# A change to a kernel

A Trainium2 kernel in raw Bass. Each change is traced through the code before it is run; then its result is given, and at the end why.

## The inputs

From the reference program:

~~~python
D_MODEL = 1024
BATCH = 1
SEQ = 128
DEPTH = 2
DEC_BATCH = 1
DEC_SEQ = 256
PAST_LEN = 128
GRID_W = 64
N_EVEN = (DEPTH + 1) // 2
N_ODD = DEPTH // 2
ROPE_THETA = 10000.0
Q_BLOCK = 128
EPS = 1e-6
DN_ALPHA = (2 * DEPTH) ** 0.25
DN_BETA = (8 * DEPTH) ** -0.25
H_A = 4
D_A = 64
H_B = 8
B_NOPE = 64
B_ROPE = 32
B_V = 64
B_QRANK = 256
B_KVRANK = 128
H_C = 8
G_C = 2
D_C = 64
H_D = 8
D_D = 64
NA_ROWS = 8
NA_COLS = 16
PEER_HEADS = 8
PEER_KEYS = 128
PEER_EXPERTS = PEER_KEYS * PEER_KEYS
PEER_DKEY = 256
PEER_TOPK = 16
PEER_CHUNK = 128
EVEN_SIZES = (H_A * 2 * D_A, H_A * 2 * D_A, H_A * 2 * D_A, B_QRANK, B_KVRANK, B_ROPE)
ODD_SIZES = (H_C * D_C, G_C * D_C, G_C * D_C, H_D * D_D, H_D * D_D, H_D * D_D)
EVEN_IN = 3 * H_A * 2 * D_A + B_QRANK + B_KVRANK + B_ROPE
ODD_IN = H_C * D_C + 2 * G_C * D_C + 3 * H_D * D_D
EVEN_MIX = H_A * 2 * D_A + H_B * B_V
ODD_MIX = H_C * D_C + H_D * D_D
kernel_name = 'hybrid_diffusion_prefix_step'
~~~

The reference program's inputs, by name, type and shape:

~~~text
x_prompt: float32 [1, 128, 1024]
x_sample: float32 [1, 256, 1024]
cache_a_k: float32 [1, 1, 128, 4, 2, 64]
cache_a_v: float32 [1, 1, 128, 4, 128]
cache_b_ckv: float32 [1, 1, 128, 128]
cache_b_kr: float32 [1, 1, 128, 32]
cache_c_k: float32 [1, 1, 128, 2, 64]
cache_c_v: float32 [1, 1, 128, 2, 64]
cache_d_k: float32 [1, 1, 128, 8, 64]
cache_d_v: float32 [1, 1, 128, 8, 64]
c: float32 [1, 1024]
c_ctx: float32 [1024]
w_mod: float32 [2, 1024, 6144]
b_mod: float32 [2, 6144]
ln1_g: float32 [2, 1024]
ln1_b: float32 [2, 1024]
ln2_g: float32 [2, 1024]
ln2_b: float32 [2, 1024]
ev_w_in: float32 [1, 1024, 1952]
ev_lam_q1: float32 [1, 64]
ev_lam_k1: float32 [1, 64]
ev_lam_q2: float32 [1, 64]
ev_lam_k2: float32 [1, 64]
ev_g_sub: float32 [1, 128]
ev_g_cq: float32 [1, 256]
ev_w_uq: float32 [1, 256, 768]
ev_g_ckv: float32 [1, 128]
ev_w_ukv: float32 [1, 128, 1024]
ev_w_out: float32 [1, 1024, 1024]
od_w_in: float32 [1, 1024, 2304]
od_g_qn: float32 [1, 64]
od_g_kn: float32 [1, 64]
od_rpb: float32 [1, 8, 15, 31]
od_w_out: float32 [1, 1024, 1024]
pk_w_q: float32 [2, 1024, 2048]
pk_k1: float32 [2, 128, 128]
pk_k2: float32 [2, 128, 128]
pk_u: float32 [2, 16384, 1024]
pk_v: float32 [2, 16384, 1024]
~~~

## The kernel

This version passes the check below. Parts that the changes do not touch are left out, as marked.

~~~python
from contextlib import ExitStack
import concourse.bass as bass
from concourse import mybir
F32 = mybir.dt.float32
U32 = mybir.dt.uint32
F32R = mybir.dt.float32r
F16 = mybir.dt.float16
ALU = mybir.AluOpType
ACT = mybir.ActivationFunctionType
AX = mybir.AxisListType
P = 128
D = 1024
KC = D // P
NT = 3
TOK = NT * P
# ... lines 16 to 20 left out
RING = 4
HEADS = 8
TOPK = 16
KEYS = 128
STOK = TOK - P
QUARTER = 32
PIECE = 8
PIECES = STOK // PIECE
SPILL = 64
# ... lines 30 to 35 left out
GLS = 4
# ... lines 37 to 41 left out
MODS = LAYERS * 6 * KC
# ... lines 43 to 56 left out
A_KT = A_QT + 8 * TOK
A_P = A_KT + 8 * 512
A_PT = A_P + 2 * TOK
A_TMP = A_PT + 2 * TOK
A_TAB = A_TMP + 2048
A_MROW = A_TAB + T_N
A_N = A_MROW + 2 * 512
A_BIAS, A_SC = A_QR, A_QR + 4096
SLAB = 44096
Q_G = SLAB - KEYS * STOK
S_HI = 29760
Q_S = Q_G
Q_V = Q_S + NT * 16 * 128
Q_I = Q_V + NT * 16 * 16
Q_IF = Q_I + NT * 16 * 16
Q_TV = Q_IF + NT * 16 * 16
Q_TP = Q_TV + NT * 128
Q_AB = Q_TP + NT * 128
Q_ABF = Q_AB + 2 * NT * 128
Q_EQ = Q_ABF + 2 * NT * 128
Q_ID = Q_EQ + 2048
Q_QS = Q_ID + 3 * NT * 128
Q_W32 = Q_QS
Q_KEYS = Q_QS + 2 * TOK
assert Q_KEYS + 2 * KEYS <= A_TAB and A_N <= S_HI
OA_N = KEYS * PIECE // 2
Q_HFS = 0
Q_HP = Q_HFS + KC * STOK
Q_GL = Q_HP + D
Q_SEL = Q_GL + GLS * STOK
Q_ROWS = Q_SEL + 5 * P
Q_HFP = Q_ROWS
Q_OA = Q_ROWS
Q_OB = Q_OA + 4 * OA_N
Q_IOT = Q_OB + 2 * OA_N
Q_IOE = Q_IOT + OA_N
Q_IT = Q_IOE + KEYS // 2
Q_SW = Q_IT + 2 * STOK
Q_RING = Q_G - ROWS * D
assert Q_SW + STOK <= Q_RING + FULL * D and Q_ROWS <= Q_RING
# ... lines 97 to 102 stand in the diff
    **dict.fromkeys(("gt_ps", "gt_evicted"), [4, 4, 4, 4]),
    **dict.fromkeys(("h_act", "h_dve", "xhi_act", "xlo_dve", "xlo_pool"), [3, 3, 3, 3]),
    **dict.fromkeys(("var", "std", "factors", "centred"), [3, 3, 3, 3]),
    **dict.fromkeys(("qk_ps",), [8, 16, 5, 8]),
    **dict.fromkeys(("qkT_dve",), [4, 8, 3, 4]),
    **dict.fromkeys(("qkT_act",), [4, 8, 2, 4]),
    **dict.fromkeys(("sc_ps", "p_ready", "pT_ready", "pT_ps", "o_ps", "o_ready", "mx"), [24, 24, 24, 24]),
# ... lines 110 to 115 stand in the diff
    **dict.fromkeys(("s_ps", "qs_ready"), [16, 16]),
    **dict.fromkeys(("s_ready",), [12, 12]),
    **dict.fromkeys(("pr_evicted",), [12, 15]),
    **dict.fromkeys(("o_turned", "oT_hi", "oT_ready"), [6, 6]),
    **dict.fromkeys(("it_ready", "pick_ps"), [3, 3]),
    **dict.fromkeys(("picked",), [1, 1]),
    **dict.fromkeys(("tv_ready", "tv_exp"), [2, 2]),
}
def since(name, n):
    return sum(SIGNALS[name][:n])
def build(nc, a):
    ctx = ExitStack()
    with ctx:
        sems = {}
        def sem(name):
            if name not in sems:
                sems[name] = ctx.enter_context(nc.semaphore(name))
            return sems[name]
        def sb(name, n):
            return ctx.enter_context(nc.sbuf_tensor(name, [P, n], F32))
        ring = sb("ring", RING * 1024)
        slab_at = nc.sbuf_base
        arena = sb("arena", SLAB)
        X = sb("x", 3 * D)
        def sbr(name, n):
            return ctx.enter_context(nc.sbuf_tensor(name, [P, n], F32R))
        def in_slab(name, first, n):
            return nc.alloc_sbuf_tensor_at(name, [P, n], F32R, offset=slab_at + 4 * first)
        ring_hi, ring_lo = (in_slab(name, S_HI + RING * 1024 * i, RING * 1024) for i, name in
# ... lines 145 to 150 stand in the diff
        bmod = sb("bmod", MODS)
        cT = sb("cT", 16)
        lncol = sb("lncol", 64)
        cs = sb("cs", KC * 32)
        pick = sb("pick", 2)
        stat = sb("stat", 3 * 12)
        mv = sb("mv", 6)
        rstd = sb("rstd", 3)
        nmean = sb("nmean", 3)
        nm = sb("nm", 24)
        nms = sb("nms", 24)
        rs = sb("rs", 24)
        rr = sb("rr", 24)
        lam = sb("lam", 6)
        ss = sb("ss", 32)
        ss2 = sb("ss2", 32)
        ps = ctx.enter_context(nc.psum_tensor("ps", [P, 8, 512], F32))
        def ar(off, n):
            return arena[:, off:off + n]
        uq_w, ukv_w, ckvT = ar(A_KT, 1536), ar(A_KT + 1536, 1024), ar(A_KT + 2560, 512)
        cqT = ar(A_P, 2 * TOK)
        ident = const[:, C_ID:C_ID + 128]
        iota = const[:, C_IOTA:C_IOTA + 128]
        ones = const[:, C_ONES:C_ONES + 128]
        Xv = X[:, :].rearrange("p (t d) -> p t d", t=NT)
# ... lines 176 to 181 stand in the diff
            return HFS[:, k:kn, P * t - P:P * t] if t else HFP[:, k:kn, :]
        xh = x_hi[:, :].rearrange("p (k t) -> p k t", k=KC)
        xl = x_lo[:, :].rearrange("p (k t) -> p k t", k=KC)
        modv = mod[:, :].rearrange("p (c l j k) -> p l j k c", c=2, l=LAYERS, j=6)
        def gate_room(n):
            return ar(Q_GT if n % 2 else A_GT, 2 * D).rearrange("p (c d) -> p c d", c=2)
        def norm_room(n):
            return ar(Q_LN if n % 2 else A_LN, 2 * D)
        def diag_room(n, c):
            return work_room(n) if c == 0 else ar(Q_DIAG if n % 2 else A_DIAG, D)
        def work_room(n):
            return ar(Q_WORK if n % 2 else A_WORK, D)
        def f32(x):
            return x.bitcast(F32)
        slot = [ring[:, n * 1024:(n + 1) * 1024] for n in range(RING)]
        slot_hi = [ring_hi[:, n * 1024:(n + 1) * 1024] for n in range(RING)]
        slot_lo = [ring_lo[:, n * 1024:(n + 1) * 1024] for n in range(RING)]
        GL = ar(Q_GL, GLS * STOK).rearrange("p (s t) -> p s t", s=GLS)
        SW = ar(Q_SW, STOK)
        HP = ar(Q_HP, D)
        HSEL, GATEP, WSEL = (ar(Q_SEL + P * i, P) for i in range(3))
        ROWU, ROWV = (ar(Q_SEL + P * i, P).bitcast(U32) for i in (3, 4))
        row = [ar(Q_RING + D * i, D) for i in range(ROWS)]
        OA = ar(Q_OA, 4 * OA_N).bitcast(F16).rearrange("p (b j e t) -> p b j e t", b=2, j=2, e=KEYS)
        OB = ar(Q_OB, 2 * OA_N).bitcast(F16).rearrange("p (b t e) -> p b t e", b=2, t=PIECE)
        IOE = ar(Q_IOE, KEYS // 2).bitcast(F16)
        G = ar(Q_G, KEYS * STOK).rearrange("p (e t) -> p e t", e=KEYS)
        PR = ar(A_PR, 3 * 2304).rearrange("p (t n) -> p t n", t=NT)
        QR = ar(A_QR, 3 * 768).rearrange("p (t n) -> p t n", t=NT)
        KR = ar(A_KR, 4 * 768).rearrange("p (b h n) -> p b h n", b=4, h=8)
        VR = ar(A_VR, 4 * 512).rearrange("p (b n) -> p b n", b=4)
        CA = ar(A_CA, 1024).rearrange("p (j n) -> p j n", j=2)
        CB = ar(A_CB, 256)
        QT = ar(A_QT, 8 * TOK).rearrange("p (j t) -> p j t", j=8)
        KT = ar(A_KT, 8 * 512).rearrange("p (j t) -> p j t", j=8)
        PB = ar(A_P, 2 * TOK).rearrange("p (j t) -> p j t", j=2)
        PT = ar(A_PT, 2 * TOK).rearrange("p (j t) -> p j t", j=2)
        TAB = ar(A_TAB, T_N)
        def out_rows(l, t, c, n):
            if c < 512:
# ... lines 222 to 225 left out
        IOT = ar(Q_IOT, OA_N).bitcast(F16).rearrange("p (e t) -> p e t", e=KEYS)
        IT16 = ar(Q_IT, 2 * STOK).bitcast(F16).rearrange("p (q t) -> p q t", q=4)
        MROW = ar(A_MROW, 1024).rearrange("p (i n) -> p i n", i=2)
        ktab = ar(Q_KEYS, 2 * KEYS)
        lq = lambda j: ar(A_TMP + 256 + 64 * j, 64)
        start, size, total = {}, {}, 0
        for l in range(LAYERS):
            for stage, chunks in ((("in", l), 4 * -(-IN_W[l] // 512)),
                                  *((m, 4 * MOD_STAGES[m][1]) for m in (("mod_b", "mod_c"), ("mod_d",))[l]),
                                  (("out", l), 8), (("q", l), 16), (("uv", l), 2 * KEYS)):
                start[stage], size[stage] = total, chunks
                total += chunks
        def turn_of(c):
            return c // RING + 1
        raw = set()
        for l in range(LAYERS):
            c0 = start["uv", l]
            raw.update(range(c0, c0 + 2 * KEYS))
# ... lines 244 to 251 left out
        def u_chunk(l, b):
            c0 = start["uv", l]
            return c0 + b if b < SPILL else c0 + 128 if b == SPILL else c0 + 129 + 2 * (b - SPILL - 1)
        def v_chunk(l, b):
            c0 = start["uv", l]
            return c0 + SPILL + (b + GLS) % SPILL if b < SPILL else c0 + 255 if b == KEYS - 1 else c0 + 130 + 2 * (b - SPILL)
# ... lines 258 to 261 left out
        MIDDLE = [(b - GLS) % SPILL for b in range(SPILL)]
# ... lines 263 to 267 left out
        def wait_loaded(engine, c):
            engine.wait_ge(loaded(c % RING), 16 * turn_of(c))
# ... lines 270 to 280 left out
        def used(pos):
            return sem(f"slot_used{pos}")
# ... lines 283 to 328 left out
        gl_dram = nc.dram_tensor("gelu_half", (SPILL, P, STOK), F32, kind="Internal").ap()
        block = ctx.enter_context(nc.Block())
        @block.sync
        def _(sp):
            def load(c, src):
# ... lines 334 to 336 left out
                elif c - RING in raw:
                    sp.wait_ge(used(pos), turn_of(c - RING))
                else:
                    sp.wait_ge(lo_done(pos), split_turn(c - RING))
                sp.dma_start(slot[pos], src).then_inc(loaded(pos), 16)
# ... lines 342 to 353 left out
            for l in range(LAYERS):
# ... lines 355 to 369 left out
                def fetch(b):
                    sp.wait_ge(sem(f"gl_stored{b % GLS}"), 16 * (SPILL // GLS - 1) * (l + 1))
                    sp.dma_start(GL[:, b % GLS, :], gl_dram[b]).then_inc(sem(f"gl_loaded{b % GLS}"), 16)
                src_of = {u_chunk(l, b): u[b] for b in range(KEYS)}
                src_of.update({v_chunk(l, b): v[b] for b in range(KEYS)})
# ... lines 375 to 377 left out
                for b in range(SPILL):
                    load(c0 + b + RING, src_of[c0 + b + RING])
                    if b < SPILL - GLS:
                        store(b)
                for i in range(SPILL):
                    load(c0 + SPILL + RING + i, src_of[c0 + SPILL + RING + i])
                    if i < SPILL - GLS:
                        fetch(MIDDLE[i + GLS])
# ... lines 386 to 388 left out
        def _(pool):
# ... lines 390 to 401 left out
            def low(c):
                pos = c % RING
                pool.wait_ge(hi_done(pos), split_turn(c))
                pool.tensor_tensor(slot_lo[pos], slot[pos], f32(slot_hi[pos]), ALU.subtract
# ... lines 406 to 412 left out
            def features(n):
                for t in range(NT):
                    pool.wait_ge(sem("xhi_act"), since("xhi_act", n) + t + 1)
                    r = slice(P * t, P * t + P)
                    pool.tensor_tensor(xl[:, XLO:, r], modulated(n, XLO, KC, t), f32(xh[:, XLO:, r]), ALU.subtract
# ... lines 418 to 423 left out
            def last_bias(t):
                pool.wait_ge(sem("scaled"), t + 1)
                pool.tensor_tensor(Xv[:, t, :], Xv[:, t, :], norm_room(3)[:, D:2 * D], ALU.add
                                   ).then_inc(sem("y_ready"), 1)
            def gather(l, r):
                at = row_slot[r]
                if at in row_slot[:r]:
                    last = max(i for i in range(r) if row_slot[i] == at)
# ... lines 432 to 434 left out
                pool.indirect_dma_start(row[at], None, table, bass.IndirectOffsetOnAxis(where[:, k:k + 1], axis=0)
                                        ).then_inc(sem(f"row_in{at}"), 16)
            def experts(l):
                c0 = start["uv", l]
                pool.wait_ge(sem("p_rows"), l + 1)
                for r in range(2 * P):
                    if r == EARLY_DOTS:
                        pool.wait_ge(sem("g_ps"), since("g_ps", l) + PIECES)
                    if r == 200:
                        pool.wait_ge(sem("w_ready"), since("w_ready", l) + QUARTER)
                        norm_rows(2 * l + 1)
                    gather(l, r)
                split(c0 + 2 * KEYS, c0 + 2 * KEYS + RING)
# ... lines 448 to 501 left out
        def _(pe):
            mm = pe.matmul
            pe.wait_ge(sem("silu_ready"), 1)
            def parts(out, x, y, first, last, check=False):
                mm(out, x[0], y[0], start=first, stop=False, skip_group_check=check)
                mm(out, x[0], y[1], start=False, stop=False, skip_group_check=check)
                return mm(out, x[1], y[0], start=False, stop=last, skip_group_check=check)
# ... lines 509 to 517 left out
            def mod_products(g, n, w):
                for j in range(4):
                    k = 4 * (n % 2) + j
                    r = slice(256 * (n // 2), 256 * (n // 2) + 256)
# ... lines 522 to 544 left out
            def mod_chunk(stage, n):
# ... lines 546 to 550 left out
                mod_products(g, q, slot[c % RING]).then_inc(used(c % RING), 1)
# ... lines 552 to 555 left out
            def project(stage, width, columns, between=None):
                groups = (width + 511) // 512
                def share(g, q, t):
                    n = in_width(stage[1], g) if stage[0] == "in" else 512
                    pos = (start[stage] + 4 * g + q) % RING
                    r = slice(P * t, P * t + P)
                    for k in range(2):
                        w = slice(512 * k, 512 * k + n)
                        ins = parts(ps[:, t + 3 * (g % 2), 0:n], (xh[:, 2 * q + k, r], xl[:, 2 * q + k, r]),
                                    (slot_hi[pos][:, w], slot_lo[pos][:, w]), q == 0 and k == 0, q == 3 and k == 1)
                    return ins
                for g in range(groups):
# ... lines 568 to 571 left out
                    if g == 0 and stage[0] == "in":
                        for tiles in ((0, 1), (2,)):
                            for q in range(4):
# ... lines 575 to 580 left out
                                if t == NT - 1:
                                    ins.then_inc(used((c + q) % RING), 1)
                    elif g < groups - 1:
                        for q in range(4):
# ... lines 585 to 591 left out
                            ins.then_inc(used((c + q) % RING), 1)
                    else:
                        for t in range(NT):
                            bank_free(t)
                            for q in range(4):
# ... lines 597 to 599 left out
                                if t == NT - 1:
                                    ins.then_inc(used((c + q) % RING), 1)
# ... lines 602 to 608 left out
            def columns_of(c, out, first=0):
                pos = c % RING
                pe.wait_ge(lo_done(pos), split_turn(c))
                for k in range(KC):
                    r = slice(P * k, P * k + P)
                    ins = parts(out, (slot_hi[pos][:, r], slot_lo[pos][:, r]), (xh[:, k, first:], xl[:, k, first:]),
                                k == 0, k == KC - 1)
                ins.then_inc(used(pos), 1)
# ... lines 617 to 704 left out
                    ins.then_inc(sem("hp_ps"), 1)
            def retrieve(l):
                pe.wait_ge(sem("keys_in"), 16 * (l + 1))
                for c in range(17):
                    if c < 16:
                        if c >= 2:
                            pe.wait_ge(sem("qs_ready"), since("qs_ready", l) + c - 1)
                        columns_of(start["q", l] + c, ps[:, 6 + c % 2, 0:TOK])
                    if c >= 1:
                        m = c - 1
                        pe.wait_ge(sem("qs_ready"), since("qs_ready", l) + m + 1)
                        if m == 4:
                            pe.wait_ge(sem("hp_ready"), since("hp_ready", l) + 2)
                        if m % 4 == 0 and m >= 8:
                            pe.wait_ge(sem("s_ready"), since("s_ready", l) + NT * (m // 4 - 1))
                        for t in range(NT):
                            ins = mm(ps[:, t + 3 * (m // 4 % 2), P * (m % 4):P * (m % 4) + P],
                                     ar(Q_QS, 2 * TOK)[:, TOK * (m % 2) + P * t:TOK * (m % 2) + P * t + P],
                                     ktab[:, KEYS * (m % 2):KEYS * (m % 2) + KEYS], start=True, stop=True)
                        ins.then_inc(sem("s_ps"), 1)
            def picks(l):
                pe.wait_ge(sem("s_ready"), since("s_ready", l) + 12)
                pe.wait_ge(sem("picked"), since("picked", l) + 1)
                for q in range(3):
                    for t in range(1, NT):
                        ins = pe.transpose(ps[:, 3 + q, P * t - P:P * t],
                                           ar(Q_ID, 9 * 128)[:, 128 * (NT * q + t):128 * (NT * q + t) + 128], ident)
                    ins.then_inc(sem("pick_ps"), 1)
            def experts(l):
                at = {name: since(name, l) for name in ("gelu", "w_ready", "g_ready", "oh_ready")}
                def build(p):
                    pe.wait_ge(sem("oh_ready"), at["oh_ready"] + p + 1)
                    if p >= 2:
                        pe.wait_ge(sem("g_ready"), at["g_ready"] + p - 1)
                    for t in range(PIECE):
                        for j in range(2):
                            ins = mm(ps[:, 2 * (p % 2) + t // 4, P * (t % 4):P * (t % 4) + P], OA[:, p % 2, j, :, t],
                                     OB[:, p % 2, t, :], start=(j == 0), stop=(j == 1))
                    ins.then_inc(sem("g_ps"), 1)
                def hidden(b):
# ... lines 745 to 750 stand in the diff
                                 start=(k == 0), stop=(k == KC - 1))
                    ins.then_inc(used(c % RING), 1)
                def outer(b):
                    c = v_chunk(l, b)
                    wait_loaded(pe, c)
                    pe.wait_ge(sem("w_ready"), at["w_ready"] + (b + 1 if b >= SPILL else MIDDLE.index(b) + 1))
                    for t in range(1, NT):
                        for q in range(2):
                            ins = mm(ps[:, t + 3 * q, :], GL[:, b % GLS, P * t - P:P * t],
                                     slot[c % RING][:, 512 * q:512 * q + 512], start=(b == MIDDLE[0]), stop=(b == KEYS - 1),
                                     skip_group_check=True)
                    ins.then_inc(used(c % RING), 1)
                for b in range(PLAIN):
                    hidden(b)
                picks(l)
                for b in range(PLAIN, SPILL):
                    hidden(b)
                    for p in pieces_of(b):
                        build(p)
                pe.wait_ge(sem("it_ready"), since("it_ready", l) + 3)
                pe.wait_ge(sem("g_ready"), at["g_ready"] + PIECES)
                for b in MIDDLE:
                    outer(b)
                hidden(SPILL)
                for b in range(SPILL, KEYS):
                    if b + 1 < KEYS:
                        hidden(b + 1)
                    m = b - KEYS + 4
                    if m >= 0:
                        if m:
                            pe.wait_ge(sem("gt_evicted"), since("gt_evicted", 2 * l + 1) + m)
                        gate(2 * l + 1, m // 2, m % 2, 0)
                    outer(b)
            for l in range(LAYERS):
                n = 2 * l
                if l:
                    turn("h_turned", lambda t, c: Xv[:, t, c:c + P], lambda t: wait_centred(n - 1, t))
                project(("in", l), IN_W[l], lambda t: wait_h(n, t))
                if l == 0:
                    for m in range(4):
# ... lines 791 to 815 left out
                project(("out", l), D, lambda t: pe.wait_ge(sem("oT_ready"), since("oT_ready", l) + 2 * t + 2),
# ... lines 817 to 823 left out
        def _(act):
            fn = act.activation
            act.wait_ge(sem("cT_in"), 16)
            csv = cs[:, :].rearrange("p (k r) -> p k r", k=KC)[:, :, 0:2]
            ctv = cT[:, :].rearrange("p (k c) -> p k c", k=KC)
            act.wait_ge(sem("pad_set"), 1)
            fn(csv, ctv, ACT.Exp, scale=-1.0).then_inc(sem("silu_exp"), 1)
            def mod_rows(g):
                if g >= 2:
                    act.wait_ge(sem("mod_turned"), g - 1)
                fn(MROW[:, g % 2, :], ps[:, 6 + g % 2, :], ACT.Copy).then_inc(sem("mod_rows"), 1)
# ... lines 835 to 838 left out
            fn(lam[:, 2:4], lam[:, 0:2], ACT.Exp).then_inc(sem("lam_exp"), 1)
            def high(c):
                pos = c % RING
                wait_loaded(act, c)
                fn(slot_hi[pos], slot[pos], ACT.Copy).then_inc(hi_done(pos), 1)
            def done(c):
                act.wait_ge(used(c % RING), turn_of(c))
# ... lines 846 to 856 left out
            def feature_half(n, t):
                l, w = n // 2, n % 2
                act.wait_ge(sem("h_turned"), since("h_turned", n) + 2 * t + 2)
                for k in range(4, KC):
                    ins = fn(modulated(n, k, k + 1, t)[:, 0, :], ps[:, t + 3, P * k - 512:P * k - 512 + P], ACT.Identity,
# ... lines 862 to 864 left out
            def feature_high(n, t):
                act.wait_ge(sem("h_act"), since("h_act", n) + t + 1)
                act.wait_ge(sem("h_dve"), since("h_dve", n) + t + 1)
                fn(xh[:, :, P * t:P * t + P], modulated(n, 0, KC, t), ACT.Copy).then_inc(sem("xhi_act"), 1)
            def gate_row(n, m, bank):
                act.wait_ge(sem("gt_ps"), since("gt_ps", n) + m + 1)
                fn(gate_room(n)[:, m // 2, 512 * (m % 2):512 * (m % 2) + 512], ps[:, bank, :], ACT.Copy
                   ).then_inc(sem("gt_evicted"), 1)
            def attention(l, g, mods=None):
                d, nq, nk, _, scale = group(l, g)
                for n in range(1, nq + nk, 2):
                    act.wait_ge(sem("qk_ps"), since("qk_ps", 2 * l + g) + n + 1)
                    if n < nq:
                        fn(QT[0:d, n, :], ps[0:d, 6 + n % 2, 0:TOK], ACT.Copy).then_inc(sem("qkT_act"), 1)
# ... lines 879 to 881 left out
                    else:
                        fn(KT[0:d, n - nq, :], ps[0:d, 6 + n % 2, :], ACT.Copy).then_inc(sem("qkT_act"), 1)
                biased = l == 1 and g == 1
                for n in range(PAIRS + 1):
                    if n < PAIRS:
                        for i in (2 * n, 2 * n + 1):
# ... lines 888 to 891 left out
                                act.wait_ge(sem("pT_ps"), since("pT_ps", 2 * l + g) + i - 1)
                            in_sb = biased and t > 0
                            src = SC[:, i % 2, 0:kn] if in_sb else ps[:, i % 2, 0:kn]
                            fn(PB[:, i % 2, 0:kn], src, ACT.Exp, bias=nms[:, i:i + 1], scale=1.0 if in_sb else scale,
                               accum_out=rs[:, i:i + 1]).then_inc(sem("p_ready"), 1)
                    if n:
                        for m in (2 * n - 2, 2 * n - 1):
                            j, t = job(l, g, m)
                            kn = P if t == 0 else TOK
                            act.wait_ge(sem("pT_ps"), since("pT_ps", 2 * l + g) + m + 1)
                            if m >= 2:
                                act.wait_ge(sem("o_ps"), since("o_ps", 2 * l + g) + m - 1)
                            fn(PT[:, m % 2, 0:kn], ps[:, 2 + m % 2, 0:kn], ACT.Copy).then_inc(sem("pT_ready"), 1)
                            if mods:
                                mod_done(mods[0], mods[1] + m)
                    if (l, g) == (0, 1) and n == 5:
                        root(ss2[:, 0:12], ss[:, 0:12], 1 / 128, "sub_ss", "sub_root", NT)
            def root(dst, src, scale, wait, done, pieces=1):
                act.wait_ge(sem(wait), pieces)
                fn(dst, src, ACT.Sqrt, scale=scale, bias=epsc).then_inc(sem(done), 1)
            def queries(l):
                for q in range(2):
                    act.wait_ge(sem("hp_ps"), since("hp_ps", l) + q + 1)
                    fn(HP[:, 512 * q:512 * q + 512], ps[:, 4 + q, :], ACT.Copy).then_inc(sem("hp_ready"), 1)
                for c in range(17):
                    if c < 16:
                        g = start["q", l] + c
                        act.wait_ge(used(g % RING), turn_of(g))
                        if c >= 2:
                            act.wait_ge(sem("s_ps"), since("s_ps", l) + c - 1)
                        fn(ar(Q_QS, 2 * TOK)[:, TOK * (c % 2):TOK * (c % 2) + TOK], ps[:, 6 + c % 2, 0:TOK],
                           ACT.Copy).then_inc(sem("qs_ready"), 1)
                        done(g)
                    if c >= 1 and c % 4 == 0:
                        cg = c // 4 - 1
                        act.wait_ge(sem("s_ps"), since("s_ps", l) + 4 * cg + 4)
                        for t in range(NT):
                            o = Q_S + t * 2048 + 512 * cg
                            fn(ar(o, 512), ps[:, t + 3 * (cg % 2), :], ACT.Copy
                               ).then_inc(sem("s_ready"), 1)
# ... lines 932 to 939 stand in the diff
                        c = start["uv", l] + 2 * SPILL - GLS + b - SPILL if b < SPILL + GLS else v_chunk(l, b - GLS)
                        act.wait_ge(used(c % RING), turn_of(c))
                    fn(GL[:, b % GLS, :], ps[:, 6 + b % 2, 0:STOK], ACT.Gelu).then_inc(sem("gelu"), 1)
                def part(p):
                    act.wait_ge(sem("g_ps"), at["g_ps"] + p + 1)
                    for h in range(2):
                        col = PIECE * p + 4 * h
                        ins = fn(G[:, :, col:col + 4],
                                 ps[:, 2 * (p % 2) + h, :].rearrange("p (t e) -> p e t", t=4), ACT.Copy)
                    ins.then_inc(sem("g_ready"), 1)
                def exponents(i, first, n):
                    act.wait_ge(sem("tv_ready"), since("tv_ready", l) + i + 1)
                    fn(ar(Q_TV + first, n), ar(Q_TV + first, n), ACT.Exp).then_inc(sem("tv_exp"), 1)
                for b in range(SPILL):
                    gelu(b)
                    if b == 12:
                        exponents(0, 0, P)
                    if b == 29:
                        exponents(1, P, STOK)
                    if b == PLAIN - 1:
                        for q in range(3):
                            act.wait_ge(sem("pick_ps"), since("pick_ps", l) + q + 1)
                            fn(IT16[:, q, :] if q < 2 else SW, ps[:, 3 + q, 0:STOK], ACT.Copy,
                               scale=1.0 if q < 2 else G_SCALE).then_inc(sem("it_ready"), 1)
# ... lines 964 to 972 stand in the diff
                        act.wait_ge(sem("p_dots"), l + 1)
                        fn(WSEL, HSEL, ACT.Gelu).then_inc(sem("p_gelu"), 1)
                    m = b - KEYS + 4
                    if m >= 0:
                        gate_row(2 * l + 1, m, 0)
                for c in range(start["uv", l] + 2 * KEYS - RING, start["uv", l] + 2 * KEYS - 2):
                    done(c)
            epsc = lam[:, 5:6]
            def deviation(n, t):
                act.wait_ge(sem("var"), since("var", n) + t + 1)
                fn(rstd[:, t:t + 1], mv[:, 2 * t + 1:2 * t + 2], ACT.Sqrt, bias=epsc).then_inc(sem("std"), 1)
            def normalize(n, t):
                deviation(n, t)
                act.wait_ge(sem("factors"), since("factors", n) + t + 1)
                fn(Xv[:, t, :], Xv[:, t, :], ACT.Identity, scale=rstd[:, t:t + 1], bias=nmean[:, t:t + 1]
                   ).then_inc(sem("centred"), 1)
            high(0)
            wait_features(0)
            feature_half(0, 0)
            feature_half(0, 1)
            feature_high(0, 0)
            high(1)
            feature_high(0, 1)
            feature_half(0, 2)
            feature_high(0, 2)
            high(2)
            high(3)
            for l in range(LAYERS):
                n = 2 * l
                for g in range((IN_W[l] + 511) // 512):
                    w = in_width(l, g)
                    last = g == (IN_W[l] + 511) // 512 - 1
                    if not last:
                        for q in range(4):
                            done(start["in", l] + 4 * g + q)
                    if l == 0 and g == 1:
                        root(ss2[:, 0:3], ss[:, 0:3], 1 / 256, "cq_ss", "cq_root")
                        root(ss2[:, 3:6], ss[:, 3:6], 1 / 128, "ckv_ss", "ckv_root")
                    for t in range(NT):
                        if last and t < NT - 1:
                            act.wait_ge(sem("rows_ps"), since("rows_ps", n) + t + 1)
                        elif last:
                            c = start["in", l] + 4 * g + 3
                            act.wait_ge(used(c % RING), turn_of(c))
                        fn(PR[:, t, 512 * g:512 * g + w], ps[:, t + 3 * (g % 2), 0:w], ACT.Copy
# ... lines 1018 to 1023 left out
                if l == 0:
                    for m in range(4):
                        mod_done("mod_b", m)
                    for k in range(2):
                        act.wait_ge(sem("c_ps"), k + 1)
                        fn(cqT[:, TOK * k:TOK * k + TOK], ps[:, k, 0:TOK], ACT.Copy).then_inc(sem("cT_ready"), 1)
                    act.wait_ge(sem("c_ps"), 3)
                    fn(ckvT[:, :], ps[:, 2, :], ACT.Copy).then_inc(sem("cT_ready"), 1)
                    m = 0
                    for t in range(NT):
                        for q in range(2):
                            act.wait_ge(sem("up_ps"), m + 1)
                            w = 512 - 256 * q
                            fn(QR[:, t, 512 * q:512 * q + w], ps[:, 4 + m % 4, 0:w], ACT.Copy
                               ).then_inc(sem("up_ready"), 1)
                            m += 1
                    for b in range(4):
                        for q in range(2):
                            act.wait_ge(sem("up_ps"), m + 1)
                            kv = ps[:, 4 + m % 4, :].rearrange("p (h j n) -> p h j n", h=4, j=2)
                            fn(KR[:, b, 4 * q:4 * q + 4, 0:64], kv[:, :, 0, :], ACT.Copy)
                            fn(VR[:, b, 256 * q:256 * q + 256].rearrange("p (h n) -> p h n", h=4), kv[:, :, 1, :],
                               ACT.Copy).then_inc(sem("up_ready"), 1)
# ... lines 1047 to 1052 left out
                for b in range(6):
                    act.wait_ge(sem("o_turned"), since("o_turned", l) + b + 1)
                    t, q = b // 2, b % 2
                    fn(xh[:, 4 * q:4 * q + 4, P * t:P * t + P], ps[:, t + 3 * q, :].rearrange("p (k n) -> p k n", k=4),
                       ACT.Copy).then_inc(sem("oT_hi"), 1)
# ... lines 1058 to 1079 left out
                if l == 0:
                    done(start["uv", l] + 2 * KEYS - 2)
                    wait_features(n + 2)
                    feature_half(n + 2, 0)
                    done(start["uv", l] + 2 * KEYS - 1)
# ... lines 1085 to 1095 left out
        def _(dve):
# ... lines 1097 to 1105 left out
            csv = cs[:, :].rearrange("p (k r) -> p k r", k=KC)[:, :, 0:2]
            ctv = cT[:, :].rearrange("p (k c) -> p k c", k=KC)
# ... lines 1108 to 1114 left out
            for at in range(KC, MODS, 3 * KC):
                link(ts(bmod[:, at:at + KC], bmod[:, at:at + KC], 1.0, None, ALU.add))
# ... lines 1117 to 1129 left out
            link(tt(lam[:, 4:5], lam[:, 3:4], lam[:, 2:3], ALU.subtract))
            link(ts(lam[:, 4:5], lam[:, 4:5], -LAM_INIT, None, ALU.add))
            link(ts(rows[:, R_SUB:R_SUB + 128], rows[:, R_SUB:R_SUB + 128], 1.0 - LAM_INIT, None, ALU.mult))
            def combined(n):
                l, w = n // 2, n % 2
                g, b = (lncol[:, 16 * (n - 1) + 8 * i:16 * (n - 1) + 8 * i + 8].unsqueeze(2).to_broadcast([P, KC, 2])
                        for i in range(2))
                scale, shift = modv[:, l, 3 * w + 1], modv[:, l, 3 * w]
                tmp = ss2[:, 0:2 * KC].rearrange("p (k c) -> p k c", k=KC)
# ... lines 1139 to 1142 left out
            def features(n):
# ... lines 1144 to 1154 left out
                def low(t):
                    r = slice(P * t, P * t + P)
                    dve.wait_ge(sem("xhi_act"), since("xhi_act", n) + t + 1)
                    tt(xl[:, 0:XLO, r], modulated(n, 0, XLO, t), f32(xh[:, 0:XLO, r]), ALU.subtract
# ... lines 1159 to 1175 left out
            def diagonals(n):
                l, w = n // 2, n % 2
                for c in range(2):
                    tt(diag_room(n, c).rearrange("p (k n) -> p k n", k=KC),
                       ident.unsqueeze(1).to_broadcast([P, KC, P]),
                       modv[:, l, 3 * w + 2, :, c:c + 1].to_broadcast([P, KC, P]), ALU.mult
                       ).then_inc(sem("diag"), 1)
            def out_columns(l):
                for b in range(6):
                    dve.wait_ge(sem("oT_hi"), since("oT_hi", l) + b + 1)
                    t, q = b // 2, b % 2
                    r = slice(P * t, P * t + P)
                    tt(xl[:, 4 * q:4 * q + 4, r], ps[:, t + 3 * q, :].rearrange("p (k n) -> p k n", k=4),
                       f32(xh[:, 4 * q:4 * q + 4, r]), ALU.subtract).then_inc(sem("oT_ready"), 1)
            def norm(n):
# ... lines 1191 to 1194 left out
                def residual(t):
                    sampled = n % 2 == 0 or t > 0
                    if n % 2:
                        if t:
                            c = v_chunk(n // 2, KEYS - 1)
                            dve.wait_ge(used(c % RING), turn_of(c))
                    else:
                        c = start["out", n // 2]
                        if t == 0:
                            dve.wait_ge(used((c + 3) % RING), turn_of(c + 3))
                        if t < NT - 1:
                            dve.wait_ge(sem("rows_ps"), since("rows_ps", n + 1) + t + 1)
                        else:
                            dve.wait_ge(used((c + 7) % RING), turn_of(c + 7))
# ... lines 1209 to 1258 left out
            def prep0():
                dve.wait_ge(sem("pr_evicted"), since("pr_evicted", 0) + 3)
                dve.wait_ge(sem("table_in"), 16)
                for at, w, off, r, name in ((N_CQ, 256, 0, R_CQ, "cq"), (N_CKV, 128, 3, R_CKV, "ckv")):
                    x = PR[:, :, at:at + w]
# ... lines 1264 to 1267 left out
                for at, w, off, r, name in ((N_CQ, 256, 0, R_CQ, "cq"), (N_CKV, 128, 3, R_CKV, "ckv")):
                    x = PR[:, :, at:at + w]
# ... lines 1270 to 1326 left out
            def attention(l, g, mods=None):
# ... lines 1328 to 1343 left out
                for n in range(PAIRS + 2):
# ... lines 1345 to 1360 left out
                    if n >= 2:
                        r = slice(2 * n - 4, 2 * n - 2)
# ... lines 1363 to 1386 left out
            def retrieve(l):
# ... lines 1388 to 1390 left out
                dve.tensor_copy(IOT, iota.unsqueeze(2).to_broadcast([P, KEYS, PIECE]))
# ... lines 1392 to 1421 left out
                def winners(first, last):
# ... lines 1423 to 1429 left out
                    m = slice(HEADS * first, HEADS * last)
                    link(dve.tensor_copy(ss[:, m], Tf[:, m, 0]))
                    tt(Tf[:, m], Tf[:, m], ss[:, m].unsqueeze(2).to_broadcast([P, HEADS * (last - first), TOPK]),
                       ALU.subtract).then_inc(sem("tv_ready"), 1)
# ... lines 1434 to 1451 left out
                def gates(i, first, last, out):
                    dve.wait_ge(sem("tv_exp"), since("tv_exp", l) + i + 1)
                    m = slice(HEADS * first, HEADS * last)
                    link(dve.tensor_reduce(ss[:, m], Tf[:, m], AX.X, ALU.add))
                    link(dve.reciprocal(ss2[:, m], ss[:, m]))
                    return tt(out.rearrange("p (m n) -> p m n", n=TOPK), Tf[:, m],
                              ss2[:, m].unsqueeze(2).to_broadcast([P, HEADS * (last - first), TOPK]), ALU.mult)
                winners(0, 1)
                pairs(0, 1)
                first, second = ar(Q_ID, P), ar(Q_ID + NT * P, P)
                stt(ar(Q_EQ, P), first, float(KEYS), second, ALU.mult, ALU.add)
                link(stt(ar(Q_EQ + P, P), second, float(KEYS), first, ALU.mult, ALU.add))
                ts(ROWU, ar(Q_EQ, P), float(l * KEYS * KEYS), None, ALU.add)
                link(ts(ROWV, ar(Q_EQ + P, P), float(l * KEYS * KEYS), None, ALU.add))
                dve.tensor_copy(ss[:, 24:25], ss[:, 0:1]).then_inc(sem("p_rows"), 1)
                winners(1, NT)
                gates(0, 0, 1, GATEP)
                pairs(1, NT)
                gates(1, 1, NT, ar(Q_ID + 7 * P, STOK)).then_inc(sem("picked"), 1)
            def experts(l):
                at = {name: since(name, l) for name in ("gelu", "w_ready", "g_ps", "e1_ready", "row_used")}
                dve.wait_ge(sem("it_ready"), since("it_ready", l) + 3)
                link(dve.tensor_copy(IT16[:, 2, :], SW))
                link(tt(IT16[:, 3, :], SW, IT16[:, 2, :], ALU.subtract))
                def one_hots(p):
                    col = slice(PIECE * p, PIECE * p + PIECE)
                    def over(q):
                        return IT16[:, q, col].unsqueeze(1).to_broadcast([P, KEYS, PIECE])
                    if p >= 2:
                        dve.wait_ge(sem("g_ps"), at["g_ps"] + p - 1)
                    high, low = OA[:, p % 2, 0], OA[:, p % 2, 1]
                    tt(low, over(0), IOT[:, :, :], ALU.is_equal).then_inc(sem("e1_ready"), 1)
                    tt(OB[:, p % 2], IT16[:, 1, col].unsqueeze(2).to_broadcast([P, PIECE, KEYS]),
                       IOE.unsqueeze(1).to_broadcast([P, PIECE, KEYS]), ALU.is_equal)
                    dve.wait_ge(sem("e1_ready"), at["e1_ready"] + p + 1)
                    tt(high, low, over(2), ALU.mult)
                    tt(low, low, over(3), ALU.mult).then_inc(sem("oh_ready"), 1)
                def product(b):
                    if b < SPILL - GLS:
                        dve.wait_ge(sem(f"gl_loaded{b % GLS}"), 16 * ((SPILL // GLS - 1) * l + b // GLS + 1))
                    else:
# ... lines 1493 to 1498 stand in the diff
                    row_in(k)
                    dve.tensor_tensor_reduce(row[row_slot[k]], row[row_slot[k]], HP, 1.0, 0.0, ALU.mult, ALU.add,
                                             HSEL[:, k:k + 1]).then_inc(sem("row_used"), 1)
                def weigh():
                    dve.wait_ge(sem("p_gelu"), l + 1)
                    link(tt(WSEL, WSEL, GATEP, ALU.mult))
                def accumulate(k):
                    row_in(P + k)
                    x = row[row_slot[P + k]]
                    if k:
                        dve.wait_ge(sem("row_used"), at["row_used"] + P + k)
                        stt(HP, x, WSEL[:, k:k + 1], HP, ALU.mult, ALU.add).then_inc(sem("row_used"), 1)
                    else:
                        ts(HP, x, WSEL[:, 0:1], None, ALU.mult).then_inc(sem("row_used"), 1)
                dots, sums = 0, 0
                for p in range(PIECES):
                    one_hots(p)
                dve.wait_ge(sem("g_ready"), since("g_ready", l) + PIECES)
                product(MIDDLE[0])
                for i in range(SPILL):
                    if i + 1 < SPILL:
                        product(MIDDLE[i + 1])
# ... lines 1521 to 1528 stand in the diff
                        if dots < P:
                            dot(dots)
                            dots += 1
                            if dots == P:
                                dve.wait_ge(sem("row_used"), at["row_used"] + P)
                                dve.tensor_copy(ss[:, 25:26], HSEL[:, P - 1:P]).then_inc(sem("p_dots"), 1)
                    if b == SPILL + 18:
                        weigh()
                    while b >= SPILL + 18 and sums < P and 44 * sums < P * (b - SPILL - 17):
                        accumulate(sums)
                        sums += 1
                dve.wait_ge(sem("row_used"), at["row_used"] + 2 * P)
            for l in range(LAYERS):
                n = 2 * l
                features(n)
                if l:
                    affine(n - 1)
                (prep0 if l == 0 else prep1)()
                if l == 0:
                    mod_columns(4)
                attention(l, 0, ("mod_d", 0) if l else ("mod_b", 4))
                attention(l, 1, None if l else ("mod_c", 0))
                dve.wait_ge(sem("mod_ready"), 24 if l else 18)
                diagonals(n)
                for m in ((1, 2), (3,))[l]:
                    combined(m)
                out_columns(l)
                norm(n)
                features(n + 1)
                affine(n)
                retrieve(l)
                experts(l)
                norm(n + 1)
def kernel(**inputs):
    import numpy as np
    import concourse.bacc as _bacc
    from concourse import mybir as _mybir
    from concourse.bass_utils import run_bass_kernel_spmd as _run
    g = {k: np.asarray(v) for k, v in inputs.items()}
    f = np.float32
# ... lines 1569 to 1587 left out
    for rot, c_cos, c_sin in ((64, T_COSA, T_SINA), (32, T_COSB, T_SINB)):
# ... lines 1589 to 1592 left out
        for t in range(2):
            r = slice(128 * t, 128 * t + 128)
# ... lines 1595 to 1633 left out
    for k, v in arrays.items():
        v = np.ascontiguousarray(v)
        assert v.dtype == np.float32, k
# ... lines 1637 to 1649 left out
~~~

## The check

Each version is built for the chip and then run in the instruction-level simulator with its race detector on. The run must end, and the outputs must be finite and agree with the reference within bounds. A version can fail by a data race, a semaphore race, a deadlock, NaN or inf, wrong values, a read of memory that it has not written, or a refusal by the build. The simulator fills memory that was never written with NaN and refuses most reads of bytes that still belong to an earlier tile.

## Change 1, to the kernel above

~~~diff
--- before.py
+++ after.py
@@ -97,6 +97,10 @@
 A_MOD = A_KT - 16 * 1024
 A_GT, A_LN, A_DIAG, A_WORK = A_QT, A_KT, A_P, A_QT + 2 * D
 Q_LN, Q_GT, Q_DIAG, Q_WORK = Q_G, Q_G + 2 * D, Q_G + 4 * D, Q_G + 5 * D
+Q_XS = Q_WORK + D
+Q_US = Q_XS + 2 * KC * STOK
+USLOTS = 3
+assert Q_US + USLOTS * 2 * D <= Q_G + SPILL * STOK
 SIGNALS = {
     **dict.fromkeys(("h_turned",), [6, 6, 6, 6]),
     **dict.fromkeys(("diag",), [2, 2, 2, 2]),
@@ -110,6 +114,7 @@
     **dict.fromkeys(("rows_ps",), [2, 2, 2, 2]),
     **dict.fromkeys(("g_ps", "g_ready", "oh_ready", "e1_ready"), [PIECES, PIECES]),
     **dict.fromkeys(("gelu", "w_ready"), [128, 128]),
+    **dict.fromkeys(("us_hi", "us_spent"), [KEYS - SPILL, KEYS - SPILL]),
     **dict.fromkeys(("row_used",), [256, 256]),
     **dict.fromkeys(("hp_ps", "hp_ready"), [2, 2]),
     **dict.fromkeys(("p_rows", "p_dots", "p_gelu"), [1, 1]),
@@ -145,6 +150,7 @@
                             enumerate(("ring_hi", "ring_lo")))
         x_hi, x_lo = (in_slab(name, S_HI + 2 * RING * 1024 + KC * TOK * i, KC * TOK) for i, name in
                       enumerate(("x_hi", "x_lo")))
+        xs, us = in_slab("xs_split", Q_XS, 2 * KC * STOK), in_slab("u_split", Q_US, USLOTS * 2 * D)
         const = sb("const", C_N)
         rows = sb("rows", R_N)
         mod = sb("mod", MODS * 2)
@@ -176,6 +182,10 @@
         HF = ar(0, KC * TOK).rearrange("p (k t) -> p k t", k=KC)
         HFS = ar(Q_HFS, KC * STOK).rearrange("p (k t) -> p k t", k=KC)
         HFP = ar(Q_HFP, KC * P).rearrange("p (k t) -> p k t", k=KC)
+        xs_hi, xs_lo = (xs[:, KC * STOK * i:KC * STOK * i + KC * STOK].rearrange("p (k t) -> p k t", k=KC) for i in range(2))
+        def u_half(b, i):
+            at = 2 * D * (b % USLOTS) + D * i
+            return us[:, at:at + D]
         def modulated(n, k, kn, t):
             if n % 2 == 0:
                 return HF[:, k:kn, P * t:P * t + P]
@@ -745,6 +755,16 @@
                     if b >= 2:
                         pe.wait_ge(sem("gelu"), at["gelu"] + b - 1)
                     c = u_chunk(l, b)
+                    if b >= SPILL:
+                        if b == SPILL:
+                            pe.wait_ge(sem("xs_lo"), l + 1)
+                        pe.wait_ge(used(c % RING), turn_of(c))
+                        for k in range(KC):
+                            r = slice(P * k, P * k + P)
+                            ins = parts(ps[:, 6 + b % 2, 0:STOK], (u_half(b, 0)[:, r], u_half(b, 1)[:, r]),
+                                        (xs_hi[:, k, :], xs_lo[:, k, :]), k == 0, k == KC - 1)
+                        ins.then_inc(sem("us_spent"), 1)
+                        return
                     wait_loaded(pe, c)
                     for k in range(KC):
                         ins = mm(ps[:, 6 + b % 2, 0:STOK], slot[c % RING][:, P * k:P * k + P], HFS[:, k, :],
@@ -932,8 +952,11 @@
             def experts(l):
                 at = {name: since(name, l) for name in ("g_ps",)}
                 def gelu(b):
-                    c = u_chunk(l, b)
-                    act.wait_ge(used(c % RING), turn_of(c))
+                    if b < SPILL:
+                        c = u_chunk(l, b)
+                        act.wait_ge(used(c % RING), turn_of(c))
+                    else:
+                        act.wait_ge(sem("us_spent"), since("us_spent", l) + b - SPILL + 1)
                     if GLS <= b < SPILL:
                         act.wait_ge(sem(f"gl_stored{b % GLS}"), 16 * ((SPILL // GLS - 1) * l + b // GLS))
                     if b >= SPILL:
@@ -964,9 +987,24 @@
                     if b >= PLAIN:
                         for p in pieces_of(b):
                             part(p)
+                def products_done(e):
+                    act.wait_ge(sem("w_ready"), since("w_ready", l) + MIDDLE.index(e) + 1)
+                def high_u(b):
+                    if b < SPILL + USLOTS:
+                        products_done(min((Q_US - Q_G + 2 * D * (b - SPILL + 1) - 1) // STOK, MIDDLE[-1]))
+                    else:
+                        act.wait_ge(sem("us_spent"), since("us_spent", l) + b - SPILL - USLOTS + 1)
+                    wait_loaded(act, u_chunk(l, b))
+                    fn(u_half(b, 0), slot[u_chunk(l, b) % RING], ACT.Copy).then_inc(sem("us_hi"), 1)
+                products_done((Q_US - Q_G - 1) // STOK)
+                fn(xs_hi, HFS, ACT.Copy).then_inc(sem("xs_hi"), 1)
+                high_u(SPILL)
+                high_u(SPILL + 1)
                 for b in range(SPILL, KEYS):
                     if b == SPILL:
                         gelu(b)
+                    if b + 2 < KEYS:
+                        high_u(b + 2)
                     if b + 1 < KEYS:
                         gelu(b + 1)
                     if b == SPILL + 16:
@@ -1493,6 +1531,13 @@
                         dve.wait_ge(sem("gelu"), at["gelu"] + b + 1)
                     w = GL[:, b % GLS, :]
                     stt(w, w, 1.0 / G_SCALE, G[:, b, :], ALU.mult, ALU.mult).then_inc(sem("w_ready"), 1)
+                def low_x():
+                    dve.wait_ge(sem("xs_hi"), l + 1)
+                    tt(xs_lo, HFS, f32(xs_hi), ALU.subtract).then_inc(sem("xs_lo"), 1)
+                def low_u(b):
+                    c = u_chunk(l, b)
+                    dve.wait_ge(sem("us_hi"), since("us_hi", l) + b - SPILL + 1)
+                    tt(u_half(b, 1), slot[c % RING], f32(u_half(b, 0)), ALU.subtract).then_inc(used(c % RING), 1)
                 def row_in(r):
                     dve.wait_ge(sem(f"row_in{row_slot[r]}"), 16 * row_turn(l, r))
                 def dot(k):
@@ -1521,8 +1566,15 @@
                     while dots < EARLY_DOTS + MIDDLE_DOTS * (i + 1) // SPILL:
                         dot(dots)
                         dots += 1
+                    if i == SPILL - 10:
+                        low_x()
+                    if i == SPILL - 2:
+                        low_u(SPILL)
+                low_u(SPILL + 1)
                 for b in range(SPILL, KEYS):
                     product(b)
+                    if b + 2 < KEYS:
+                        low_u(b + 2)
                     if b == SPILL + QUARTER:
                         diagonals(2 * l + 1)
                     for _ in range(3):
~~~

### Trace

**Step 1. The hunks.**
- Constants: `Q_XS`, `Q_US`, `USLOTS = 3` and an assert, inside the G area.
- `SIGNALS`: `us_hi`, `us_spent`, 64 each per layer.
- Tensors `xs`, `us` (F32R) in the slab.
- Views `xs_hi`, `xs_lo`, and `u_half(b, i)`, slot `b % USLOTS`.
- PE `hidden(b)`, b >= 64: waits `xs_lo` and `used`, split products into bank 6 + b%2, increments `us_spent`, no longer `used`.
- ACT `gelu(b)`: waits `us_spent` for b >= 64.
- ACT: `products_done`, `high_u`, the xs copy, and `high_u(b + 2)` in the loop.
- DVE: `low_x`, `low_u`; `low_u` increments `used`.
- DVE loops: calls at i = 54, i = 62, after the loop, and per b.

**Step 2. Addresses.** Q_G = 44096 - 32768 = 11328. Q_WORK = 16448, Q_XS = 17472, Q_US = 21568, end 21568 + 6144 = 27712. The assert's limit is 11328 + 64·256 = 27712, so it holds with equality. G[e] occupies 256 columns from Q_G + 256e. Hence xs covers G[24..39] (high 24..31, low 32..39) and us covers G[40..63]: slot 0 is 40..47, slot 1 is 48..55, slot 2 is 56..63. In each slot the high half is the first four rows. `ring_hi` begins at 29760, beyond the end. `diagonals(2l + 1)` uses Q_DIAG and Q_WORK, which end at Q_XS.

**Step 3. The xs copy against G readers.** MIDDLE is 60, 61, 62, 63, 0, ..., 59. `product(b)` reads `G[:, b, :]`. `products_done((Q_US - Q_G - 1) // STOK)` gives e = 39, index 43, hence w_ready >= 44 past the base. Rows 24..39 have indices 28..43, so all have been read. `low_x` at i = 54 runs on DVE after product index 55 and waits `xs_hi`; its rows 32..39 were read by the same queue and the completed w_ready covers them through ACT. PE waits `xs_lo` at l + 1, one increment per layer. This copy is ordered.

**Step 4. Operands.** The high halves come from ACT Copy into F32R, the low halves from DVE subtract into F32R; the ring split does the same with its subtract on GpSimd. `xs_hi` and HFS are both [P, 8, 256]. Each matmul output is 256 fp32 columns in one bank, and the first product starts at k == 0. Bank reuse is still held by `gelu` >= at + b - 1. Nothing illegal appears here.

**Step 5. Counts and progress.** Chunk c0+128 is u64, 129 is u65, 130 is v64, 131 is u66. `low_u` gives each upper u chunk its single `used` increment; the next increment at that position needs the next load, which waits for this one. DVE at i = 62 waits `us_hi` 1. That needs load 128, which needs `used` of chunk 124, that is v56, from `outer(56)`; its w_ready of 61 was issued already. `low_u(65)` needs load 129, behind `outer(57)`, also satisfiable. Then PE `hidden(64)` finds `xs_lo` and `used`, ACT `gelu(64)` finds `us_spent` 1, and `product(64)` runs. At b = 65 ACT calls `high_u(67)`: chunk 133 waits on chunk 129, freed by `low_u(65)`. At b = 66 `high_u(68)` needs 135 behind 131, and load 134 behind `outer(64)`, which follows `hidden(65)`. No cycle forms. Last trip: b = 125 calls `high_u(127)` on chunk 253, and the later `done` calls see its DVE increment.

**Step 6. Steady reuse of us slots.** For b = 67, slot 67 % 3 = 1 was used by 64, and the wait is `us_spent` >= 67 - 64 - 3 + 1 = 1, meaning `hidden(64)` is complete. DVE writes the low half after `us_hi`, so it inherits this order. Three apart stays in the same slot whatever the starting phase.

**Step 7. First fill of the slots.** Does the guard name the rows that are written? It computes `Q_US - Q_G + 2 * D * (b - SPILL + 1) - 1`, which treats b = 64 as slot 0. But `at = 2 * D * (b % USLOTS)`, and 64 % 3 = 1, 65 % 3 = 2, 66 % 3 = 0.
- b = 64: guard (10240 + 2048 - 1)//256 = 47, w_ready 52. The high write covers G[48..51]. The guard alone is short by four products.
- b = 65: guard (10240 + 4096 - 1)//256 = 55, index 59, w_ready 60. The high write covers G[56..59], indices 60..63, needing 64.
- b = 66: guard min(63, 59) = 59, w_ready 64. Slot 0 is safe.

**Step 8. Can `wait_loaded` supply the missing order?** The load of chunk c waits `used` of c - RING.
For b = 64, chunk 128 waits on chunk 124. `v_chunk(b)` is c0 + 64 + (b + 4) % 64, so 124 is b = 56. `outer(56)` waits w_ready 61, so products through row 56 have finished before the data arrives. G[48..51] is covered by this chain.
For b = 65, chunk 129 waits on chunk 125, b = 57. `outer(57)` waits w_ready 62, so rows 56 and 57 are covered. Rows 58 and 59 (indices 62 and 63) are not.

**Step 9. Any other order for rows 58 and 59?** DVE issues `product(58)` at i = 61 and `product(59)` at i = 62, with dots possibly between. They wait on `gl_loaded` from fetches issued at i = 58 and 59 of the SP loop; that bounds their start, not their end. ACT runs only the xs copy, `high_u(64)` and then `high_u(65)`. Its waits are w_ready 44, 52, 60, `us_spent` none, and the two loads. `low_u(64)` follows `product(59)` on DVE, but ACT does not wait for it before `high_u(65)`: the first wait that would see it is `us_spent` in `gelu(64)`, which comes later. SP does not wait on it either before load 129. The overview page of the Trainium skill says engines run independently and synchronise only through semaphores. So ACT's write of columns 25664..26687 and DVE's reads of G[58] and G[59] (26176..26687) have no order between them. The DMA's duration may keep them apart in time, but supplies no dependency.

**Step 10. Low halves.** `low_u(64)` writes G[52..55] and `low_u(65)` G[60..63], both on DVE after every lower product; w_ready is not awaited there directly, but each waits `us_hi`, and ACT's `high_u` before it stands behind the load chain of step 8 with w_ready 61 or more, which covers indices 56..59 and 0..3. The PE reads only after `used`. No second fault stands out.

**Step 11. Weighing.** Slots, values and progress hold otherwise. The one fault is the phase mismatch between `b % USLOTS` and the `b - SPILL` guard: for b = 64 it is repaired by the ring's chain, for b = 65 it leaves two rows of G exposed. The missing order exists on every schedule; wrong values would need ACT to arrive early, which a load of half a megabyte makes less likely. The forecast is a data race between the ACT write of `u_half(65, 0)` and the DVE reads in `product(58)` and `product(59)`.

Verdict before the run: it fails with a data race (chance of passing: 17 in 100).

### Result

The version failed with a data race.

~~~text
RaceCondition: Single-core race (core 0)
WRITE(u_split_54) without proper synchronization with prior op READ(arena) which is DVE instruction #1112, but this WRITE is only synchronized with DVE instructions through #1107.
Prior Instruction I-19979 : DVE TensorScalarPtr wait:S[gl_loaded2]>=240 out=[dt.float32@arena_set+3584:[[44096, 128], [1, 256]]] in=[dt.float32@arena_set+3584:[[44096, 128], [1, 256]], 0.00006103515625, dt.float32@arena_set+26176:[[44096, 128], [1, 256]]] op0=AluOpType.mult reverse0=False op1=AluOpType.mult reverse1=False apply_transpose=False is_tensor_scalar_addr=False is_scalar_tensor_tensor=True is_tensor_tensor_scan=False negate_second_output=False  update:S[w_ready]++1
Current Instruction I-16572 : ACT Activation wait:S[slot_loaded1]>=912 out=[dt.float32r@u_split_54_set+4096:[[6144, 128], [1, 1024]]] in=[dt.float32@ring_set+1024:[[4096, 128], [1, 1024]], 0, 1, 0] func=ActivationFunctionType.Copy  update:S[us_hi]++1
~~~

## Trying a fix

Step 7 found it. `u_split_54_set+4096` is slot 2's high half, so the ACT write is `high_u(65)`; the DVE read at `arena_set+26176` is G[58]. Steps 8 and 9 rule out `slot_loaded1`. The repair must name the slot written, in `high_u`'s guard; the xs guard is right.

~~~diff
--- before.py
+++ after.py
@@ -992,5 +992,5 @@
                 def high_u(b):
                     if b < SPILL + USLOTS:
-                        products_done(min((Q_US - Q_G + 2 * D * (b - SPILL + 1) - 1) // STOK, MIDDLE[-1]))
+                        products_done(min((Q_US - Q_G + 2 * D * (b % USLOTS + 1) - 1) // STOK, MIDDLE[-1]))
                     else:
                         act.wait_ge(sem("us_spent"), since("us_spent", l) + b - SPILL - USLOTS + 1)
~~~

The guards become rows 55, 59 and 47, hence `w_ready` 60, 64 and 52 past the base. Block 65 now waits for `product(59)`, which DVE issues before `low_u(64)`; that call needs only `us_hi` 1, already given by `high_u(64)`, so no cycle forms. No count or space changes. The remaining risk is a later race that this one hid, perhaps where layer 1 reuses the slab through left-out lines. Chance of passing: 85 in 100.

The patched version passed the check.

The race detector reported no race in the patched version, which was not run on a chip. The patch cures the fault. It gives up one overlap: the copy of block 65 can no longer run beside `product(58)` and `product(59)`. Block 64's new wait, 60, stays below the 61 that its load already implies. `u_half` is another place to mend: counting its slots from `SPILL` would match the old guard.

## Why change 1 failed

The deciding rule, from the overview page of the Trainium skill, is that engines synchronise only through semaphores, so the waits before a write, directly or through a chain, have to cover another engine's last read of the bytes that are overwritten. Before the change these lines needed no such guard: `hidden(b)` read its weights straight from the ring slot, and no upper block was copied over G while `product` still read it.

A chip has the same missing order: an early ACT write would corrupt G before `product(58)` reads it. Whether timing exposes it was not run.

The trace in hindsight. Step 7 decided it by comparing the guard's row with the slot actually written, and step 8 narrowed it correctly to rows 58 and 59 through `outer(57)`. Recounted: guard 60 products, ring chain 62, needed 64. The message bears out step 9: the load's duration gives no order. Row 59 is not named by the message, but the same arithmetic left it open, and the patched guard covers both rows. The patched version supports the closures in steps 3, 5 and 6 in the simulator only.

To carry over. When rotating buffers overlay memory that is still being consumed, compute each first-fill slot's real columns from the indexing formula and compare them with the reads that its guard and its other waits together order before the write, because a start index that is not a multiple of the slot count shifts the phase.
